# One transformer block: windowed, pooled and memory mixing, gated merge, MLP

A Trainium2 kernel in raw Bass, and a series of changes to it. Each change is traced through the code, then its result is given.

The kernel walks 2048 rows in four blocks of 512, with one instruction stream per engine and explicit semaphores between the streams. The sync queue loads weight pieces into two `stage` slots; ACT writes each piece's rounded half to `w_hi`, the Vector queue writes the remainder to `w_lo`, and `hi_done` and `lo_done` count those steps. PE forms each weight product from three matmuls in the four `ring` banks of PSUM, where `tile_done` counts finished tiles and `emptied` counts the tiles taken out of each bank. The other PSUM banks, from `ATT` on, hold attention scores, transposes and norm sums. Pool computes running window sums, merges the branch terms into `resid`, takes reciprocal roots and stores the output rows.

## The inputs

The reference program's inputs, by name, type and shape:

~~~text
x: float32 [1, 2048, 1024]
mem: float32 [1, 256, 1024]
norm_mix_g: float32 [1, 1024]
norm_mem_g: float32 [1, 1024]
w_in: float32 [1, 1024, 1792]
attn_sinks: float32 [1, 8]
w_pool: float32 [1, 4, 128, 128]
pool_scale: float32 [1, 512]
w_mem_kv: float32 [1, 1024, 1024]
w_branch_attn: float32 [1, 512, 1024]
w_branch_pool: float32 [1, 512, 1024]
w_branch_mem: float32 [1, 512, 1024]
w_gate: float32 [1, 1024, 3072]
b_gate: float32 [1, 3072]
w_out: float32 [1, 1024, 1024]
norm_mlp_g: float32 [1, 1024]
w_up: float32 [1, 1024, 4096]
w_down: float32 [1, 4096, 1024]
norm_final_g: float32 [1024]
~~~

## The kernel

This version passes the check below. Parts that the changes do not touch are left out, as marked.

~~~python
import concourse.bass as bass
from concourse import mybir
from concourse.alu_op_type import AluOpType as ALU
F32 = mybir.dt.float32
F32R = mybir.dt.float32r
ACT = mybir.ActivationFunctionType
AX_X = mybir.AxisListType.X
P = 128
D = 1024
KT = D // P
SEQ = 2048
TB = 512
NBLK = SEQ // TB
TT = TB // P
CHUNK = 64
HD = 64
NQ = 8
NKV = 2
WIN_KEYS = 3 * CHUNK
GROUPS = 4
POOL_WINDOWS = (2, 4, 8, 16)
PAD = 16
NXH = 4
NMEM = 256
MT = NMEM // P
DFF = 4 * D
EPS = 1e-6
FAR = 1e30
PC = 256
ATT_SCALE = HD ** -0.5
MEM_SCALE = P ** -0.5
SLOPES = [2.0 ** (-8.0 * (h + 1) / NQ) for h in range(NQ)]
W_KV, W_Q, W_U, W_X, W_POOL = 0, 1, 3, 5, 7
W_GATE0, W_MERGE, W_OUT, W_MLP = 8, 16, 32, 36
PIECES = 68
PIECES0 = 4
G_K, G_V, G_Q, G_VT, G_UX, G_POOL = 0, 1, 2, 6, 8, 16
G_GATE0, G_MERGE, G_OUT, G_MLP, G_NEXT, G_FIN = 20, 36, 68, 84, 148, 156
TILES = 164
G0_MEM, G0_X, G0_KV, TILES0 = 0, 4, 12, 20
ATT = 4
def build(nc, a, out):
    off = [16512]
    def at(name, shape, dt, offset):
        return nc.alloc_sbuf_tensor_at(name, shape, dt, offset=offset)
    def sb(name, shape, dt=F32):
        size = 4
        for s in shape[1:]:
            size *= s
        t = at(name, shape, dt, off[0])
        off[0] += (size + 31) // 32 * 32
        return t
    KB = 1024
# ... lines 54 to 122 left out
    PM_MIX, PM_MLP, PM_MEM, PM_BG, PM_PS = 0, 8, 16, 24, 48
    ps = nc.alloc_psum_tensor("ps", [P, 8, 512], F32)
    def sem(name):
        return nc.alloc_semaphore(name)
# ... lines 127 to 175 left out
    def kp(w):
        return w.rearrange("(k p) n -> p k n", p=P)
# ... lines 178 to 186 left out
    def per_row(t, n, m):
        return t[:, 0:n].rearrange("p (h o) -> p h o", o=1).broadcast_to([P, n, m])
    def by_head(t, slot, tile, paired):
        if paired:
            return t[:, slot, :, tile * P:(tile + 1) * P].rearrange("p k (g c) -> p k g c", g=NKV)
        return t[:, slot, :, :].rearrange("p k (g c) -> p k g c", g=NKV)[:, :, :, tile * HD:(tile + 1) * HD]
    block = nc.Block()
    with block:
        @block.sync
        def _(sp):
            sp.dma_start(mem_tm[:], a["mem"][0].rearrange("(t p) n -> p t n", p=P)).then_inc(mem_ld, 16)
            for r0, n, name in ((PM_MIX, 8, "norm_mix_g"), (PM_MLP, 8, "norm_mlp_g"), (PM_MEM, 8, "norm_mem_g"),
                                (PM_BG, 24, "b_gate"), (PM_PS, 4, "pool_scale")):
                sp.dma_start(rows[r0:r0 + n, :], a[name][0].rearrange("(r c) -> r c", c=P)).then_inc(row_ld, 16)
            sp.dma_start(x_tm[:], x_rows[:, 0:TT, :]).then_inc(x_ld, 16)
            sp.dma_start(sink[:], a["attn_sinks"][0:1, :].broadcast_to([P, NQ])).then_inc(const_ld, 16)
            sp.dma_start(g_fin[:], a["norm_final_g"].rearrange("(o n) -> o n", o=1).broadcast_to([P, D]))\
                .then_inc(const_ld, 16)
            def load(slot, src, value=None, kt=KT, dst=None):
                if value is not None:
                    sp.wait_ge(lo_done, value)
                half = kt // 2
                if dst is None:
                    dst = (stage[:, slot, 0:half, :], stage[:, slot, half:kt, :])
                    src = (src[:, 0:half, :], src[:, half:kt, :])
                for to, part in zip(dst, src):
                    sp.dma_start(to, part).then_inc(w_ld[slot], 16)
            for n in range(PIECES0):
                load(n % 2, w_mkv[:, :, n * PC:(n + 1) * PC], n - 1 if n >= 2 else None)
            def load_q(n, value):
                load((W_Q + n) % 2, [w_q[:, :, g, n * 128:(n + 1) * 128] for g in range(NKV)], value,
                     dst=[stage[:, (W_Q + n) % 2, :, g * 128:(g + 1) * 128] for g in range(NKV)])
            with sp.Fori(0, NBLK) as b:
                lo0 = sp.snap(b * PIECES + (PIECES0 - 1))
                t0 = sp.snap(b * TILES + TILES0)
                row_q = sp.snap(b * TT)
                row_n = sp.snap(((b + 1) % NBLK) * TT)
                load(0, w_inv[:, :, 2 * PC:3 * PC], lo0)
                for n in range(2):
                    load_q(n, lo0 + (W_Q + n))
                for n in range(W_U, W_POOL):
                    load(n % 2, w_inv[:, :, n * PC:(n + 1) * PC], lo0 + n)
                load(1, [w_poolv[:, 0:2, :], w_poolv[:, 2:4, :]], lo0 + W_POOL,
                     dst=[stage[:, 1, k, :].rearrange("p (g c) -> p g c", g=2) for k in range(2)])
                for j in range(4):
                    load(0, w_gate[:, :, j * PC:(j + 1) * PC], lo0 + (W_GATE0 + 2 * j))
                    load(1, w_br[0][:, :, j * PC:(j + 1) * PC], lo0 + (W_GATE0 + 2 * j + 1), kt=4)
                for j in range(4):
                    cols = slice(j * PC, (j + 1) * PC)
                    base = lo0 + (W_MERGE + 4 * j)
                    load(0, w_gate[:, :, D + j * PC:D + (j + 1) * PC], base)
                    load(1, w_gate[:, :, 2 * D + j * PC:2 * D + (j + 1) * PC], base + 1)
                    load(0, w_br[1][:, :, cols], base + 2, kt=4)
                    load(1, w_br[2][:, :, cols], base + 3, kt=4)
                for j in range(4):
                    load(j % 2, w_outv[:, :, j * PC:(j + 1) * PC], lo0 + (W_OUT + j))
                    sp.wait_ge(tile_done, t0 + (G_MERGE if j < 2 else G_OUT + 4 * (j - 2) + 2))
                    sp.wait_ge(x_ld, 16)
                    sp.dma_start(xres[:, j % 2], x_rows[:, bass.ds(row_q, TT), j * PC:(j + 1) * PC])\
                        .then_inc(xres_ld[j % 2], 16)
                sp.wait_ge(tile_done, t0 + G_OUT)
                sp.wait_ge(x_ld, 16)
                sp.dma_start(x_tm[:], x_rows[:, bass.ds(row_n, TT), :]).then_inc(x_ld, 16)
                with sp.Fori(0, 4) as c:
                    base = sp.snap(lo0 + (c * 8 + W_MLP))
                    f0 = sp.snap(c * D)
                    k0 = sp.snap(c * KT)
                    for i in range(4):
                        fi = sp.snap(f0 + i * PC)
                        load(i % 2, w_upv[:, :, bass.ds(fi, PC)], base + i)
                    for i in range(4):
                        load(i % 2, w_downv[:, bass.ds(k0, KT), i * PC:(i + 1) * PC], base + (4 + i))
            load(0, w_inv[:, :, 2 * PC:3 * PC], NBLK * PIECES + PIECES0 - 1)
            load_q(0, NBLK * PIECES + PIECES0)
            for s in range(2):
                sp.wait_ge(w_ld[s], 32 * ((PIECES0 + NBLK * PIECES) // 2 + 1))
        @block.scalar
        def _(act):
            def op(*args, **kw):
                return nc.scalar.activation(*args, **kw)
            def split(slot, loads, before, kt=KT, query=False):
                act.wait_ge(w_ld[slot], loads)
                if before is not None:
                    act.wait_ge(tile_done, before)
                if query:
                    for t in range(2):
                        last = op(by_head(w_hi, slot, t, True), by_head(stage, slot, t, False), ACT.Copy)
                    last.then_inc(hi_done, 1)
                    return
                op(w_hi[:, slot, 0:kt, :], stage[:, slot, 0:kt, :], ACT.Copy).then_inc(hi_done, 1)
            def row_sums(src, t, value):
                if value is not None:
                    act.wait_ge(sums, value)
                op(sq[:].rearrange("p a n -> p (a n)"), src[:, t, :], ACT.Square,
                   accum_out=ssum[:, t:t + 1]).then_inc(sums, 1)
# ... lines 282 to 286 left out
            for k in range(KT):
                act.wait_ge(tile_done, G0_MEM + k // 2 + 1)
                op(m_hi[:, k, :], ring[:, k // 2, (k % 2) * NMEM:(k % 2 + 1) * NMEM], ACT.Copy,
                   scale=par[:, PM_MEM + k:PM_MEM + k + 1]).then_inc(half_hi, 1)
            act.wait_ge(x_ld, 16)
            act.wait_ge(var_rdy, 1)
            for t in range(TT):
# ... lines 294 to 299 left out
            for n in range(PIECES0):
                if n >= 1:
                    split((n + 1) % 2, 32 * ((n + 1) // 2 + 1), G0_KV + 2 * n)
                for z in range(2):
                    q = G0_KV + 2 * n + z
                    act.wait_ge(tile_done, q + 1)
                    dst = mem_k[:, 2 * n + z, :] if n < 2 else mem_v[:, z, (n - 2) * PC:(n - 1) * PC]
                    op(dst, ring[:, q % 4, 0:PC], ACT.Copy).then_inc(emptied[q % 4], 1)
            split(1, 32 * 3, TILES0, query=True)
            with act.Fori(0, NBLK) as b:
# ... lines 310 to 315 left out
                def hi(n, before, kt=KT, query=False):
                    split(n % 2, ld0 + 32 * (n // 2), t0 + before, kt, query)
                def copy(dst, q, src=None):
                    act.wait_ge(tile_done, t0 + (q + 1))
                    op(dst, ring[:, q % 4, :] if src is None else src, ACT.Copy).then_inc(emptied[q % 4], 1)
# ... lines 321 to 425 left out
                with act.Fori(0, 4) as c:
# ... lines 427 to 429 left out
                    for i in range(4):
                        split(1 - i % 2, ldc + 32 * ((i + 1) // 2), qc + 2 * i)
                        for z in range(2):
                            t = 2 * i + z
                            act.wait_ge(u_sq, uc + t - 1 if t >= 2 else uc)
                            act.wait_ge(tile_done, qc + (t + 1))
                            op(temp[:, z, :], ring[:, t % 4, :], ACT.Relu).then_inc(relu_rdy, 1)
# ... lines 437 to 445 left out
                for t in range(TT):
                    for z in range(2):
                        q = G_FIN + 2 * t + z
                        act.wait_ge(fsq, b8 + (2 * t + z))
                        act.wait_ge(tile_done, t0 + (q + 1))
                        op(sq[:, z, :], ring[:, q % 4, :], ACT.Square, accum_out=fsum[:, t, z:z + 1]).then_inc(fsq, 1)
        @block.vector
        def _(dve):
            v = nc.vector
            def low(slot, value, kt=KT, query=False):
                dve.wait_ge(hi_done, value)
                if query:
                    for t in range(2):
                        last = v.tensor_tensor(by_head(w_lo, slot, t, True), by_head(stage, slot, t, False),
                                               by_head(w_hi, slot, t, True).bitcast(F32), ALU.subtract)
                    last.then_inc(lo_done, 1)
                    return
                v.tensor_tensor(w_lo[:, slot, 0:kt, :], stage[:, slot, 0:kt, :], w_hi[:, slot, 0:kt, :].bitcast(F32),
                                ALU.subtract).then_inc(lo_done, 1)
# ... lines 465 to 476 left out
            v.memset(dist0[0:CHUNK, 0:CHUNK], FAR).then_inc(d, 1)
            dve.wait_ge(const_ld, 32)
            v.tensor_scalar(sink8[:], sink[:], 1.0 / ATT_SCALE, None, ALU.mult).then_inc(d, 1)
            v.tensor_scalar(g_fin[:], g_fin[:], float(D) ** 0.5, None, ALU.mult).then_inc(d, 1)
            dve.wait_ge(misc_done, 1)
            v.tensor_copy(par[:], ps[:, 6, 0:52]).then_inc(d, 1)
            dve.wait_ge(d, 11)
            v.tensor_scalar(half_bg[:], par[:, PM_BG:PM_BG + 24], 0.5, None, ALU.mult).then_inc(par_rdy, 1)
            def norm_rows(tm, nt, done, before):
                dve.wait_ge(sums, done)
                v.tensor_scalar(svar[:, 0:nt], ssum[:, 0:nt], D * EPS, None, ALU.add).then_inc(var_rdy, 1)
                dve.wait_ge(rms_rdy, before + 1)
                for t in range(nt):
                    last = v.tensor_scalar(tm[:, t, :], tm[:, t, :], srs[:, t:t + 1], float(D) ** 0.5,
                                           ALU.mult, ALU.mult)
                last.then_inc(xn_rdy, 1)
            def low_rows(k, src, g0, dst, hi_src, value, sem_):
                dve.wait_ge(half_hi, value)
                return v.scalar_tensor_tensor(out=dst, in0=src, scalar=par[:, g0 + k:g0 + k + 1],
                                              in1=hi_src.bitcast(F32), op0=ALU.mult, op1=ALU.subtract)\
                    .then_inc(sem_, 1)
            norm_rows(mem_tm, MT, MT, 0)
            low(0, 1)
            for k in range(KT):
                low_rows(k, ring[:, k // 2, (k % 2) * NMEM:(k % 2 + 1) * NMEM], PM_MEM, m_lo[:, k, :], m_hi[:, k, :],
                         k // 2 * 2 + 2, emptied[k // 2] if k % 2 else d)
            norm_rows(x_tm, TT, MT + TT, 1)
            low(1, 2)
            for k in range(KT):
                low_rows(k, ring[:, k % 4, :], PM_MIX, h_lo[:, k, :], h_hi[:, k, :], KT + k + 1, emptied[k % 4])
            for n in range(1, PIECES0 + 1):
                low((n + 1) % 2, n + 2, query=n == PIECES0)
            d0 = 15
            D_BLK = 35
            with dve.Fori(0, NBLK) as b:
                t0 = dve.snap(b * TILES + TILES0)
                e0 = dve.snap(b * (TILES // 4) + TILES0 // 4)
                b8 = dve.snap(b * 8)
                att0 = dve.snap(b * 24)
                p0 = dve.snap(b * PIECES + PIECES0)
                dd = dve.snap(b * D_BLK + d0)
                step = [0]
                def chained(ins):
                    ins.then_inc(d, 1)
                    step[0] += 1
                    dve.wait_ge(d, dd + step[0])
                def lo(n, kt=KT, query=False):
                    low(n % 2, p0 + (n + 1), kt, query)
                lo(W_Q + 1, query=True)
                lo(W_U)
                for i in range(TT):
# ... lines 528 to 537 left out
                    chained(v.tensor_tensor(mx2[:], mx[:], sink8[:], ALU.max))
                    chained(v.tensor_scalar(nb[:], mx2[:], -ATT_SCALE, None, ALU.mult))
                    v.tensor_tensor(sn[:], sink[:], nb[:], ALU.add).then_inc(nb_rdy, 1)
                    if i == 0:
                        v.tensor_copy(dist0[:], dist[:]).then_inc(d, 1)
                        step[0] += 1
                    lo(n + 1, kt=2 if n + 1 == W_POOL else KT)
                    dve.wait_ge(ex_done, b8 + (i + 1))
                    chained(v.tensor_tensor(den2[:], den[:], es[:], ALU.add))
                    chained(v.reciprocal(rd[:], den2[:]))
                    v.tensor_tensor(scores[:], scores[:], per_row(rd, NQ, WIN_KEYS), ALU.mult).then_inc(p_rdy, 1)
                    dve.wait_ge(y_hi_done, b8 + (i + 1))
                    v.tensor_tensor(y0_lo[:, :, i * P:(i + 1) * P], ps[:, ATT, :].rearrange("p (t n) -> p t n", n=P),
                                    y0_hi[:, :, i * P:(i + 1) * P].bitcast(F32), ALU.subtract).then_inc(y_done, 1)
                lo(W_GATE0)
                dve.wait_ge(win, b * 10 + 11)
                chained(v.tensor_tensor(head[:], win_sum[:, :, PAD:2 * PAD], inv_cnt[:], ALU.mult))
                for g, w in enumerate(POOL_WINDOWS):
                    v.scalar_tensor_tensor(out=win_sum[:, g, PAD:], in0=win_sum[:, g, PAD:], scalar=1.0 / w,
                                           in1=u_pad[:, g, PAD:], op0=ALU.mult, op1=ALU.subtract)
                    last = v.memset(inv_cnt[:, g, :], 1.0 / w)
                chained(last)
                v.tensor_tensor(win_sum[:, :, PAD:2 * PAD], head[:], u_pad[:, :, PAD:2 * PAD], ALU.subtract)\
                    .then_inc(pooled, 1)
                for g in range(GROUPS):
                    dve.wait_ge(pooled_hi, b * 4 + (g + 1))
                    v.tensor_tensor(y1_lo[:, g, :], win_sum[:, g, PAD:], y1_hi[:, g, :].bitcast(F32), ALU.subtract)\
                        .then_inc(pooled_lo, 1)
                for g in range(GROUPS):
                    low_rows(g, ring[:, g, :], PM_PS, y1_lo[:, g, :], y1_hi[:, g, :],
                             b * 12 + (2 * KT + g + 1), emptied[g])
                for j in range(4):
# ... lines 570 to 573 left out
                    lo(W_GATE0 + 2 * j + 1, kt=4)
                    dve.wait_ge(ex_done, b8 + (j + 5))
                    chained(v.reciprocal(rd[:, 0:NXH], den[:, 0:NXH]))
                    v.tensor_tensor(m_scores[:], m_scores[:], per_row(rd, NXH, NMEM), ALU.mult).then_inc(p_rdy, 1)
                    lo(W_GATE0 + 2 * j + 2)
                    for z in range(2):
                        q = G_GATE0 + 4 * j + 2 + z
                        dve.wait_ge(emptied[z], e0 + (q // 4 + 1))
                        dve.wait_ge(tile_done, t0 + (q + 1))
                        v.scalar_tensor_tensor(out=resid[:, 2 * j + z, :], in0=temp[:, z, :], scalar=1.0,
                                               in1=ring[:, 2 + z, :], op0=ALU.add, op1=ALU.mult)\
                            .then_inc(emptied[2 + z], 1)
                    dve.wait_ge(y_hi_done, b8 + (j + 5))
                    v.tensor_tensor(y2_lo[:, :, j * P:(j + 1) * P], ps[:, ATT, :].rearrange("p (t n) -> p t n", n=P),
                                    y2_hi[:, :, j * P:(j + 1) * P].bitcast(F32), ALU.subtract).then_inc(y_done, 1)
                with dve.Fori(0, 4) as j:
                    qj = dve.snap(t0 + (j * 8 + G_MERGE))
# ... lines 591 to 595 left out
                    for g in range(2):
                        for z in range(2):
                            dve.wait_ge(emptied[2 * g + z], ej + 1)
                            dve.wait_ge(tile_done, qj + (4 + 2 * g + z + 1))
                            v.scalar_tensor_tensor(out=temp[:, 2 * g + z, :], in0=temp[:, 2 * g + z, :], scalar=1.0,
# ... lines 601 to 604 left out
                for m in range(KT):
                    dve.wait_ge(mrg_hi, b8 + (m + 1))
                    v.scalar_tensor_tensor(out=h_lo[:, m, :], in0=resid[:, m, :], scalar=0.5,
                                           in1=h_hi[:, m, :].bitcast(F32), op0=ALU.mult, op1=ALU.subtract)\
                        .then_inc(mrg_lo, 1)
                for j in range(4):
                    lo(W_OUT + 1 + j)
                    for z in range(2):
                        m = 2 * j + z
                        q = G_OUT + 4 * j + 2 + z
                        dve.wait_ge(emptied[z], e0 + (q // 4 + 1))
                        dve.wait_ge(tile_done, t0 + (q + 1))
                        v.tensor_tensor(resid[:, m, :], resid[:, m, :], ring[:, 2 + z, :], ALU.add)\
                            .then_inc(emptied[2 + z], 1)
                dve.wait_ge(misc_done, b * 2 + 2)
                v.tensor_scalar(fvar[:], ps[:, ATT, 0:TT], D * EPS, None, ALU.add).then_inc(nvar_rdy, 1)
                dve.wait_ge(nrms_rdy, b + 1)
                for t in range(TT):
# ... lines 623 to 626 left out
                for k in range(KT + 2):
# ... lines 628 to 631 left out
                    if k < KT:
                        if k >= 4:
                            dve.wait_ge(hm_lo, b8 + (k - 3))
                        v.scalar_tensor_tensor(out=temp[:, k % 4, :], in0=resid[:, k, :],
                                               scalar=par[:, PM_MLP + k:PM_MLP + k + 1], in1=ps[:, ATT + 1, :],
                                               op0=ALU.mult, op1=ALU.mult).then_inc(hm_full, 1)
                norm_rows(x_tm, TT, b * 4 + (MT + 2 * TT), b + 2)
                with dve.Fori(0, 4) as c:
# ... lines 640 to 652 left out
                    for i in range(4):
                        low(1 - i % 2, pc + (i + 6))
                        for z in range(2):
                            t = 8 + 2 * i + z
                            dve.wait_ge(tile_done, qc + (t + 1))
                            v.tensor_tensor(resid[:, 2 * i + z, :], resid[:, 2 * i + z, :], ring[:, t % 4, :],
                                            ALU.add).then_inc(emptied[t % 4], 1)
                for k in range(KT):
                    low_rows(k, ring[:, k % 4, :], PM_MIX, h_lo[:, k, :], h_hi[:, k, :],
                             b * 12 + (2 * KT + 4 + k + 1), emptied[k % 4])
                lo(PIECES + 1, query=True)
                for t in range(TT):
                    dve.wait_ge(fsq, b8 + (2 * t + 2))
                    v.tensor_scalar(fvar[:, t:t + 1], fsum[:, t, 0:1], fsum[:, t, 1:2], D * EPS, ALU.add, ALU.add)\
                        .then_inc(fvar_rdy, 1)
# ... lines 668 to 676 left out
        def _(pool):
            g_ = nc.gpsimd
            g_.memset(ident[:], 0.0).then_inc(win, 1)
            g_.memset(ones[:], 1.0)
            g_.memset(m_half[:], -0.5)
# ... lines 682 to 684 left out
            g_.iota(dist0[:], [[-1, WIN_KEYS]], base=CHUNK, channel_multiplier=1,
                    allow_small_or_imprecise_dtypes=True)
            g_.iota(pos[:], [[1, PAD]], base=1, channel_multiplier=0, allow_small_or_imprecise_dtypes=True)
            pool.wait_ge(win, 1)
            g_.affine_select(out=ident[:], in_=ident[:], compare_op=ALU.not_equal, fill=1.0, base=0,
                             pattern=[[-1, P]], channel_multiplier=1).then_inc(setup, 1)
            def power(dst, src, n, wait_sem, value, done):
                pool.wait_ge(wait_sem, value)
                g_.tensor_tensor(dst, src, m_half[:, 0:n], ALU.pow).then_inc(done, 1)
            power(srs[:, 0:MT], svar[:, 0:MT], MT, var_rdy, 1, rms_rdy)
            power(srs[:], svar[:], TT, var_rdy, 2, rms_rdy)
            with pool.Fori(0, NBLK) as b:
                t0 = pool.snap(b * TILES + TILES0)
                e0 = pool.snap(b * (TILES // 4) + TILES0 // 4)
                b8 = pool.snap(b * 8)
                b16 = pool.snap(b * 16)
                w0 = pool.snap(b * 10 + 1)
                for z in range(4):
                    pool.wait_ge(emptied[z], e0 + (G_UX // 4 + 1))
                steps = 0
                for g in range(GROUPS):
                    src = u_pad[:, g, :]
                    for s in range(g + 1):
                        dst = win_sum[:, g, :] if (g - s) % 2 == 0 else win_tmp[:]
                        sh, first = 2 ** s, 2 ** (s + 1) - 1
                        if steps:
                            pool.wait_ge(win, w0 + steps)
                        g_.tensor_tensor(dst[:, first:], src[:, first:], src[:, first - sh:PAD + TB - sh], ALU.add)\
                            .then_inc(win, 1)
                        steps += 1
                        src = dst
                for j in range(4):
                    ej = e0 + (j * 2 + G_MERGE // 4)
                    sj = b16 + j * 4
                    for g in range(2):
                        for z in range(2):
                            if g:
                                pool.wait_ge(sum_rdy, sj + (z + 1))
                            else:
                                pool.wait_ge(emptied[2 + z], e0 + G_MERGE // 4)
                            pool.wait_ge(emptied[2 * g + z], ej + 2)
                            dst = resid[:, 2 * j + z, :]
                            g_.tensor_tensor(dst, dst, temp[:, 2 * g + z, :], ALU.add).then_inc(sum_rdy, 1)
                for m in range(KT):
                    pool.wait_ge(sq_rdy, b8 + (m + 1))
                    if m == 1:
                        g_.tensor_tensor(sq_sum[:], sq[:, 0, :], sq[:, 1, :], ALU.add).then_inc(sq_add, 2)
                    elif m > 1:
                        pool.wait_ge(sq_add, b8 + m)
                        g_.tensor_tensor(sq_sum[:], sq_sum[:], sq[:, m % 2, :], ALU.add).then_inc(sq_add, 1)
                power(frs[:], fvar[:], TT, nvar_rdy, b + 1, nrms_rdy)
                power(srs[:], svar[:], TT, var_rdy, b + 3, rms_rdy)
                for t in range(TT):
                    power(frs[:, t:t + 1], fvar[:, t:t + 1], 1, fvar_rdy, b * 4 + (t + 1), frms_rdy)
                    for z in range(2):
                        q = G_FIN + 2 * t + z
                        pool.wait_ge(emptied[q % 4], e0 + (q // 4 + 1))
                    pool.dma_start(out_rows[:, bass.ds(b * TT + t, 1), :].rearrange("p t n -> p (t n)"), out_tm[:, t % 2, :])\
                        .then_inc(out_st[t % 2], 16)
            for s in range(2):
                pool.wait_ge(out_st[s], 32 * NBLK)
        @block.tensor
        def _(pe):
            mm = nc.tensor.matmul
            def product(dst, wh, wl, xh, xl, first, last):
                mm(dst, wh, xh, start=first, stop=False)
                mm(dst, wh, xl, start=False, stop=False)
                return mm(dst, wl, xh, start=False, stop=last)
            def transpose(dst, src, n=P):
                return nc.tensor.transpose(dst, src, ident[0:n, 0:n])
            pe.wait_ge(setup, 1)
# ... lines 756 to 786 left out
            with pe.Fori(0, NBLK) as b:
# ... lines 788 to 790 left out
                p0 = pe.snap(b * PIECES + PIECES0)
                def gemm(slot, z, bank, xh, xl, kt=KT, ready=None):
                    for k in range(kt):
                        if ready is not None:
                            ready(k)
                        wh, wl = w_hi[:, slot, k, z * P:(z + 1) * P], w_lo[:, slot, k, z * P:(z + 1) * P]
                        last = product(ring[:, bank, :], wh, wl, xh[:, k, :], xl[:, k, :], k == 0, k == kt - 1)
                    last.then_inc(tile_done, 1)
                def piece(n, q0, xh, xl, kt=KT, ready=None):
                    pe.wait_ge(lo_done, p0 + (n + 1))
                    for z in range(2):
                        q = q0 + z
                        pe.wait_ge(emptied[q % 4], e0 + q // 4)
                        gemm(n % 2, z, q % 4, xh, xl, kt, ready if z == 0 else None)
                piece(W_KV, G_K, h_hi, h_lo, ready=lambda k: pe.wait_ge(emptied[k % 4], e0 + k // 4 - 3))
                for n in range(2):
                    piece(W_Q + n, G_Q + 2 * n, h_hi, h_lo)
                pe.wait_ge(emptied[G_V], e0 + 1)
                for z in range(2):
                    pe.wait_ge(emptied[G_VT % 4 + z], e0 + G_VT // 4)
                for t in range(TT):
                    last = transpose(ring[:, G_VT % 4, t * P:(t + 1) * P], v_pad[:, t * P:(t + 1) * P])
                last.then_inc(tile_done, 1)
                transpose(ring[0:CHUNK, G_VT % 4 + 1, 0:P], v_pad[:, TB:TB + CHUNK]).then_inc(tile_done, 1)
                for i in range(TT):
                    if i == 0:
                        for q in range(G_Q, G_Q + 4):
                            pe.wait_ge(emptied[q % 4], e0 + (q // 4 + 1))
                    pe.wait_ge(y_done, b8 + i)
                    for h in range(NQ):
                        g, t = h // 4, h % 4
# ... lines 822 to 825 left out
                    piece(W_U + i, G_UX + 2 * i, h_hi, h_lo)
                    pe.wait_ge(p_rdy, b8 + (i + 1))
                    for h in range(NQ):
                        transpose(ps[:, ATT + h // 4, (h % 4) * P:(h % 4 + 1) * P], scores[:, h, 0:P])
                    for h in range(NQ):
                        last = transpose(ps[0:HD, ATT + 2 + h // 4, (h % 4) * P:(h % 4 + 1) * P], scores[:, h, P:])
                    last.then_inc(att_done, 1)
                    pe.wait_ge(pt_rdy, b8 + (i + 1))
                    if i == 0:
                        for z in range(2):
                            pe.wait_ge(emptied[G_VT % 4 + z], e0 + (G_VT // 4 + 1))
                    for h in range(NQ):
                        g = h // 4
# ... lines 839 to 843 left out
                for g in range(GROUPS):
                    pe.wait_ge(pooled_lo, b * 4 + (g + 1))
                    pe.wait_ge(emptied[g], e0 + G_POOL // 4)
                    c = slice((g % 2) * P, (g % 2 + 1) * P)
                    product(ring[:, g, :], w_hi[:, 1, g // 2, c], w_lo[:, 1, g // 2, c],
                            y1_hi[:, g, :], y1_lo[:, g, :], True, True).then_inc(tile_done, 1)
                for j in range(4):
                    n, q = W_GATE0 + 2 * j, G_GATE0 + 4 * j
                    pe.wait_ge(y_done, b8 + (j + 4))
                    for h in range(NXH):
                        if j == 0:
                            pe.wait_ge(emptied[h], e0 + ((G_UX + 4) // 4 + 1))
                        last = mm(ps[:, ATT + h // 2, (h % 2) * NMEM:(h % 2 + 1) * NMEM],
                                  q_mem[:, h, j * P:(j + 1) * P], mem_k[:, h, :], start=True, stop=True)
                    last.then_inc(att_done, 1)
                    piece(n, q, h_hi, h_lo)
                    pe.wait_ge(p_rdy, b8 + (j + 5))
                    for h in range(NXH):
                        for t in range(MT):
                            c = (h % 2) * MT + t
                            last = transpose(ps[:, ATT + 2 + h // 2, c * P:(c + 1) * P],
                                             m_scores[:, h, t * P:(t + 1) * P])
                    last.then_inc(att_done, 1)
                    piece(n + 1, q + 2, y0_hi, y0_lo, kt=4)
                    pe.wait_ge(pt_rdy, b8 + (j + 5))
                    for h in range(NXH):
                        for t in range(MT):
                            last = mm(ps[:, ATT, h * P:(h + 1) * P], mem_v[:, t, h * P:(h + 1) * P], m_pt[:, h, t, :],
                                      start=t == 0, stop=t == MT - 1)
                    last.then_inc(att_done, 1)
                with pe.Fori(0, 4) as j:
                    ej = pe.snap(e0 + (j * 2 + G_MERGE // 4))
                    pj = pe.snap(p0 + (j * 4 + W_MERGE))
                    for r, (xh, xl, kt) in enumerate(((h_hi, h_lo, KT), (h_hi, h_lo, KT),
                                                      (y1_hi, y1_lo, 4), (y2_hi, y2_lo, 4))):
                        pe.wait_ge(lo_done, pj + (r + 1))
                        if r == 3:
                            pe.wait_ge(y_done, b8 + 8)
                        for z in range(2):
                            bank = (2 * r + z) % 4
                            pe.wait_ge(emptied[bank], ej + r // 2)
                            gemm(r % 2, z, bank, xh, xl, kt)
                for j in range(4):
                    pe.wait_ge(xres_ld[j % 2], b * 32 + (16 * (j // 2) + 16))
                    for z in range(2):
                        q = G_OUT + 4 * j + z
                        pe.wait_ge(emptied[z], e0 + q // 4)
                        for t in range(TT):
                            last = transpose(ring[:, z, t * P:(t + 1) * P], xres[:, j % 2, t, z * P:(z + 1) * P])
                        last.then_inc(tile_done, 1)
                    piece(W_OUT + j, G_OUT + 4 * j + 2, h_hi, h_lo,
                          ready=(lambda k: pe.wait_ge(mrg_lo, b8 + (k + 1))) if j == 0 else None)
                pe.wait_ge(sq_add, b8 + 8)
                for t in range(TT):
                    last = mm(ps[:, ATT, t:t + 1], sq_sum[:, t * P:(t + 1) * P], ones[:, 0:1], start=True, stop=True)
                last.then_inc(misc_done, 1)
                pe.wait_ge(diag_rdy, b + 1)
                mm(ps[:, ATT + 1, :], ones[:], sq[:, 0, :], start=True, stop=True).then_inc(misc_done, 1)
                with pe.Fori(0, 4) as c:
                    ec = pe.snap(e0 + (c * 4 + G_MLP // 4))
                    pc = pe.snap(p0 + (c * 8 + W_MLP))
                    for half, (xh, xl) in enumerate(((h_hi, h_lo), (u_hi, u_lo))):
                        for i in range(4):
                            pe.wait_ge(lo_done, pc + (4 * half + i + 1))
                            for z in range(2):
# ... lines 909 to 911 left out
                                if i == 0 and z == 0:
                                    ready = (lambda k: pe.wait_ge(hm_lo, b8 + (k + 1))) if half == 0 else \
                                        (lambda k: pe.wait_ge(emptied[k % 4], ec + (k // 4 + 1)))
                                gemm(i % 2, z, t % 4, xh, xl, KT, ready)
                pe.wait_ge(xn_rdy, b + 3)
                for k in range(KT):
                    q = G_NEXT + k
                    pe.wait_ge(emptied[q % 4], e0 + q // 4)
                    for t in range(TT):
                        last = transpose(ring[:, q % 4, t * P:(t + 1) * P], x_tm[:, t, k * P:(k + 1) * P])
                    last.then_inc(tile_done, 1)
                for t in range(TT):
                    for z in range(2):
                        q = G_FIN + 2 * t + z
                        pe.wait_ge(emptied[q % 4], e0 + q // 4)
                        for k in range(4):
                            last = transpose(ring[:, q % 4, k * P:(k + 1) * P],
                                             resid[:, 4 * z + k, t * P:(t + 1) * P])
                        last.then_inc(tile_done, 1)
_INS = ["x", "mem", "norm_mix_g", "norm_mem_g", "w_in", "attn_sinks", "w_pool", "pool_scale", "w_mem_kv",
        "w_branch_attn", "w_branch_pool", "w_branch_mem", "w_gate", "b_gate", "w_out", "norm_mlp_g", "w_up",
        "w_down", "norm_final_g"]
def kernel(**inputs):
# ... lines 935 to 939 left out
    for name in _INS:
        arrays[f"in_{name}"] = np.ascontiguousarray(inputs[name])
        aps[name] = nc.dram_tensor(f"in_{name}", arrays[f"in_{name}"].shape, F32, kind="ExternalInput").ap()
    out = nc.dram_tensor("out", (1, SEQ, D), F32, kind="ExternalOutput").ap()
# ... lines 944 to 947 left out
~~~

## The check

Each version is built for the chip and then run in the instruction-level simulator with its race detector on. The run must end, and the outputs must be finite and agree with the reference within bounds. A version can fail by a data race (a PSUM bank conflict among them), a semaphore race, a deadlock, NaN or inf, wrong values, a read of memory that it has not written, or a refusal by the build. The simulator fills memory that was never written with NaN and refuses most reads of bytes that still belong to an earlier tile.

## Change 1, to the kernel above

This one passes the check and is taken as given; a later change starts from it.

~~~diff
--- before.py
+++ after.py
@@ -231,13 +231,15 @@
                 for j in range(4):
                     load(0, w_gate[:, :, j * PC:(j + 1) * PC], lo0 + (W_GATE0 + 2 * j))
                     load(1, w_br[0][:, :, j * PC:(j + 1) * PC], lo0 + (W_GATE0 + 2 * j + 1), kt=4)
-                for j in range(4):
-                    cols = slice(j * PC, (j + 1) * PC)
-                    base = lo0 + (W_MERGE + 4 * j)
-                    load(0, w_gate[:, :, D + j * PC:D + (j + 1) * PC], base)
-                    load(1, w_gate[:, :, 2 * D + j * PC:2 * D + (j + 1) * PC], base + 1)
-                    load(0, w_br[1][:, :, cols], base + 2, kt=4)
-                    load(1, w_br[2][:, :, cols], base + 3, kt=4)
+                with sp.Fori(0, 4) as j:
+                    c0 = sp.snap(j * PC)
+                    c1 = sp.snap(c0 + D)
+                    c2 = sp.snap(c0 + 2 * D)
+                    base = sp.snap(lo0 + (j * 4 + W_MERGE))
+                    load(0, w_gate[:, :, bass.ds(c1, PC)], base)
+                    load(1, w_gate[:, :, bass.ds(c2, PC)], base + 1)
+                    load(0, w_br[1][:, :, bass.ds(c2 - 2 * D, PC)], base + 2, kt=4)
+                    load(1, w_br[2][:, :, bass.ds(c2 - 2 * D, PC)], base + 3, kt=4)
                 for j in range(4):
                     load(j % 2, w_outv[:, :, j * PC:(j + 1) * PC], lo0 + (W_OUT + j))
                     sp.wait_ge(tile_done, t0 + (G_MERGE if j < 2 else G_OUT + 4 * (j - 2) + 2))
@@ -697,7 +699,6 @@
                 t0 = pool.snap(b * TILES + TILES0)
                 e0 = pool.snap(b * (TILES // 4) + TILES0 // 4)
                 b8 = pool.snap(b * 8)
-                b16 = pool.snap(b * 16)
                 w0 = pool.snap(b * 10 + 1)
                 for z in range(4):
                     pool.wait_ge(emptied[z], e0 + (G_UX // 4 + 1))
@@ -713,9 +714,10 @@
                             .then_inc(win, 1)
                         steps += 1
                         src = dst
-                for j in range(4):
-                    ej = e0 + (j * 2 + G_MERGE // 4)
-                    sj = b16 + j * 4
+                with pool.Fori(0, 4) as j:
+                    ej = pool.snap(e0 + (j * 2 + G_MERGE // 4))
+                    sj = pool.snap(b * 16 + j * 4)
+                    m = (pool.snap(j * 2), pool.snap(j * 2 + KT))
                     for g in range(2):
                         for z in range(2):
                             if g:
@@ -723,13 +725,13 @@
                             else:
                                 pool.wait_ge(emptied[2 + z], e0 + G_MERGE // 4)
                             pool.wait_ge(emptied[2 * g + z], ej + 2)
-                            dst = resid[:, 2 * j + z, :]
+                            dst = resid[:, bass.ds(m[g] - KT * g + z, 1), :].rearrange("p a n -> p (a n)")
                             g_.tensor_tensor(dst, dst, temp[:, 2 * g + z, :], ALU.add).then_inc(sum_rdy, 1)
                 for m in range(KT):
                     pool.wait_ge(sq_rdy, b8 + (m + 1))
-                    if m == 1:
-                        g_.tensor_tensor(sq_sum[:], sq[:, 0, :], sq[:, 1, :], ALU.add).then_inc(sq_add, 2)
-                    elif m > 1:
+                    if m == 0:
+                        g_.tensor_copy(sq_sum[:], sq[:, 0, :]).then_inc(sq_add, 1)
+                    else:
                         pool.wait_ge(sq_add, b8 + m)
                         g_.tensor_tensor(sq_sum[:], sq_sum[:], sq[:, m % 2, :], ALU.add).then_inc(sq_add, 1)
                 power(frs[:], fvar[:], TT, nvar_rdy, b + 1, nrms_rdy)
@@ -871,14 +873,13 @@
                             last = mm(ps[:, ATT, h * P:(h + 1) * P], mem_v[:, t, h * P:(h + 1) * P], m_pt[:, h, t, :],
                                       start=t == 0, stop=t == MT - 1)
                     last.then_inc(att_done, 1)
+                pe.wait_ge(y_done, b8 + 8)
                 with pe.Fori(0, 4) as j:
                     ej = pe.snap(e0 + (j * 2 + G_MERGE // 4))
                     pj = pe.snap(p0 + (j * 4 + W_MERGE))
                     for r, (xh, xl, kt) in enumerate(((h_hi, h_lo, KT), (h_hi, h_lo, KT),
                                                       (y1_hi, y1_lo, 4), (y2_hi, y2_lo, 4))):
                         pe.wait_ge(lo_done, pj + (r + 1))
-                        if r == 3:
-                            pe.wait_ge(y_done, b8 + 8)
                         for z in range(2):
                             bank = (2 * r + z) % 4
                             pe.wait_ge(emptied[bank], ej + r // 2)
~~~

## Change 2, on top of change 1

~~~diff
--- before.py
+++ after.py
@@ -238,12 +238,11 @@
                     base = sp.snap(lo0 + (j * 4 + W_MERGE))
                     load(0, w_gate[:, :, bass.ds(c1, PC)], base)
                     load(1, w_gate[:, :, bass.ds(c2, PC)], base + 1)
-                    load(0, w_br[1][:, :, bass.ds(c2 - 2 * D, PC)], base + 2, kt=4)
-                    load(1, w_br[2][:, :, bass.ds(c2 - 2 * D, PC)], base + 3, kt=4)
+                    load(0, w_br[1][:, :, bass.ds(c0, PC)], base + 2, kt=4)
+                    load(1, w_br[2][:, :, bass.ds(c0, PC)], base + 3, kt=4)
                 for j in range(4):
                     load(j % 2, w_outv[:, :, j * PC:(j + 1) * PC], lo0 + (W_OUT + j))
                     sp.wait_ge(tile_done, t0 + (G_MERGE if j < 2 else G_OUT + 4 * (j - 2) + 2))
-                    sp.wait_ge(x_ld, 16)
                     sp.dma_start(xres[:, j % 2], x_rows[:, bass.ds(row_q, TT), j * PC:(j + 1) * PC])\
                         .then_inc(xres_ld[j % 2], 16)
                 sp.wait_ge(tile_done, t0 + G_OUT)
@@ -729,9 +728,9 @@
                             g_.tensor_tensor(dst, dst, temp[:, 2 * g + z, :], ALU.add).then_inc(sum_rdy, 1)
                 for m in range(KT):
                     pool.wait_ge(sq_rdy, b8 + (m + 1))
-                    if m == 0:
-                        g_.tensor_copy(sq_sum[:], sq[:, 0, :]).then_inc(sq_add, 1)
-                    else:
+                    if m == 1:
+                        g_.tensor_tensor(sq_sum[:], sq[:, 0, :], sq[:, 1, :], ALU.add).then_inc(sq_add, 2)
+                    elif m > 1:
                         pool.wait_ge(sq_add, b8 + m)
                         g_.tensor_tensor(sq_sum[:], sq_sum[:], sq[:, m % 2, :], ALU.add).then_inc(sq_add, 1)
                 power(frs[:], fvar[:], TT, nvar_rdy, b + 1, nrms_rdy)
@@ -873,13 +872,14 @@
                             last = mm(ps[:, ATT, h * P:(h + 1) * P], mem_v[:, t, h * P:(h + 1) * P], m_pt[:, h, t, :],
                                       start=t == 0, stop=t == MT - 1)
                     last.then_inc(att_done, 1)
-                pe.wait_ge(y_done, b8 + 8)
                 with pe.Fori(0, 4) as j:
                     ej = pe.snap(e0 + (j * 2 + G_MERGE // 4))
                     pj = pe.snap(p0 + (j * 4 + W_MERGE))
                     for r, (xh, xl, kt) in enumerate(((h_hi, h_lo, KT), (h_hi, h_lo, KT),
                                                       (y1_hi, y1_lo, 4), (y2_hi, y2_lo, 4))):
                         pe.wait_ge(lo_done, pj + (r + 1))
+                        if r == 3:
+                            pe.wait_ge(y_done, b8 + 8)
                         for z in range(2):
                             bank = (2 * r + z) % 4
                             pe.wait_ge(emptied[bank], ej + r // 2)
~~~

The branch weight loads index with `c0`, the `x_ld` wait before each `xres` load goes, `sq_sum` again starts from a two-slot add, and the `y_done` wait returns to `r == 3`. Two things are to be checked: whether the remaining `tile_done` wait orders each `xres` load after earlier users of its bytes, and whether `y_done` covers every `y2_hi` and `y2_lo` read.

At j = 2 the `xres` load waits for `tile_done` at t0 + 70, which counts tiles 68 and 69, the transposes that read slot 0. At j = 3 it waits for t0 + 74, which counts tiles 72 and 73 on slot 1. At j = 0 and 1 it waits for t0 + 36, past every tile of the preceding block. The dropped wait at 16 named only the first `x_tm` load. That load is still covered: PE's piece `W_Q` needs `lo_done` at 6 in block 0, the sixth `low` needs `hi_done` at 6, and `split(1, 32 * 3, TILES0, query=True)` follows ACT's own `act.wait_ge(x_ld, 16)`. Matmuls complete in program order (the Trainium skill, page "TensorE: Matmul & The Clock Gate"), so tile 35 lies behind all of this.

In the printed code `y2_hi` and `y2_lo` are matmul operands only at r = 3, where the wait precedes both `gemm` calls in every trip. `b8 + 8` counts four `y0_lo` and four `y2_lo` subtracts. The last subtract itself reads `y2_hi` after `y_hi_done` at `b8 + 8`, so both buffers are complete.

Verdict: it passes the check.

Result: the version passed the check.

## Change 3, on top of change 2

~~~diff
--- before.py
+++ after.py
@@ -205,6 +205,8 @@
             def load(slot, src, value=None, kt=KT, dst=None):
                 if value is not None:
                     sp.wait_ge(lo_done, value)
+                if callable(src):
+                    src = src()
                 half = kt // 2
                 if dst is None:
                     dst = (stage[:, slot, 0:half, :], stage[:, slot, half:kt, :])
@@ -238,11 +240,12 @@
                     base = sp.snap(lo0 + (j * 4 + W_MERGE))
                     load(0, w_gate[:, :, bass.ds(c1, PC)], base)
                     load(1, w_gate[:, :, bass.ds(c2, PC)], base + 1)
-                    load(0, w_br[1][:, :, bass.ds(c0, PC)], base + 2, kt=4)
-                    load(1, w_br[2][:, :, bass.ds(c0, PC)], base + 3, kt=4)
+                    load(0, lambda: w_br[1][:, :, bass.ds(sp.snap(j * PC), PC)], base + 2, kt=4)
+                    load(1, lambda: w_br[2][:, :, bass.ds(sp.snap(j * PC), PC)], base + 3, kt=4)
                 for j in range(4):
                     load(j % 2, w_outv[:, :, j * PC:(j + 1) * PC], lo0 + (W_OUT + j))
                     sp.wait_ge(tile_done, t0 + (G_MERGE if j < 2 else G_OUT + 4 * (j - 2) + 2))
+                    sp.wait_ge(x_ld, 16)
                     sp.dma_start(xres[:, j % 2], x_rows[:, bass.ds(row_q, TT), j * PC:(j + 1) * PC])\
                         .then_inc(xres_ld[j % 2], 16)
                 sp.wait_ge(tile_done, t0 + G_OUT)
@@ -551,7 +554,7 @@
                     v.tensor_tensor(y0_lo[:, :, i * P:(i + 1) * P], ps[:, ATT, :].rearrange("p (t n) -> p t n", n=P),
                                     y0_hi[:, :, i * P:(i + 1) * P].bitcast(F32), ALU.subtract).then_inc(y_done, 1)
                 lo(W_GATE0)
-                dve.wait_ge(win, b * 10 + 11)
+                dve.wait_ge(win, b * 10 + 10)
                 chained(v.tensor_tensor(head[:], win_sum[:, :, PAD:2 * PAD], inv_cnt[:], ALU.mult))
                 for g, w in enumerate(POOL_WINDOWS):
                     v.scalar_tensor_tensor(out=win_sum[:, g, PAD:], in0=win_sum[:, g, PAD:], scalar=1.0 / w,
@@ -716,7 +719,6 @@
                 with pool.Fori(0, 4) as j:
                     ej = pool.snap(e0 + (j * 2 + G_MERGE // 4))
                     sj = pool.snap(b * 16 + j * 4)
-                    m = (pool.snap(j * 2), pool.snap(j * 2 + KT))
                     for g in range(2):
                         for z in range(2):
                             if g:
@@ -724,7 +726,7 @@
                             else:
                                 pool.wait_ge(emptied[2 + z], e0 + G_MERGE // 4)
                             pool.wait_ge(emptied[2 * g + z], ej + 2)
-                            dst = resid[:, bass.ds(m[g] - KT * g + z, 1), :].rearrange("p a n -> p (a n)")
+                            dst = resid[:, bass.ds(pool.snap(j * 2) + z, 1), :].rearrange("p a n -> p (a n)")
                             g_.tensor_tensor(dst, dst, temp[:, 2 * g + z, :], ALU.add).then_inc(sum_rdy, 1)
                 for m in range(KT):
                     pool.wait_ge(sq_rdy, b8 + (m + 1))
~~~

Branch load offsets are snapped after the `lo_done` wait, Pool's `resid` index is snapped per add, the `x_ld` wait returns, and the Vector queue's `win` wait becomes `b * 10 + 10`. Two things are to be checked: whether that `win` value covers Pool's last add into `win_sum`, and whether each `resid` index equals `2 * j + z` in both passes over `g`.

`win` starts at 1 from Pool's `g_.memset(ident[:], 0.0).then_inc(win, 1)`. Each block then issues 1 + 2 + 3 + 4 = 10 adds with one increment each, so block b ends at b * 10 + 11. Before each add but the first, Pool waits for `w0 + steps`. For the tenth, steps is 9 and the value is b * 10 + 10.

The tenth add has g = 3 and s = 3. `(g - s) % 2 == 0` selects `win_sum[:, 3, :]`, and `first` is 15, so it writes columns 15 onward from `win_tmp`. The Vector queue's `head` product reads `win_sum[:, :, PAD:2 * PAD]`, columns 16 to 31 of all four groups. Its wait at b * 10 + 10 is the value that releases Pool's tenth add. The read of group 3 and the write of the same columns can then run together, with nothing between them: a data race on `win_sum`.

The `resid` index is sound: `pool.snap(j * 2) + z` does not contain g and gives row 2j + z in both passes.

Verdict: it fails with a data race.

Result: the version failed with a data race.

~~~text
RaceCondition: Single-core race (core 0)
READ(win_sum_68) without proper synchronization with prior op WRITE(win_sum_68) which is Pool instruction #26, but this READ is only synchronized with Pool instructions through #25.
Prior Instruction I-2412 :  PL TensorTensor wait:S[win]>=R[Pool_tmp_2409] out=[dt.float32@win_sum_68_set+1599:[[2112, 128], [1, 513]]] in=[dt.float32@win_tmp_69_set+15:[[528, 128], [1, 513]], dt.float32@win_tmp_69_set+7:[[528, 128], [1, 513]]] op=AluOpType.add  update:S[win]++1
Current Instruction I-1717 : DVE TensorTensor wait:S[win]>=R[DVE_tmp_1714] out=[dt.float32@head_107_set:[[64, 128], [1, 64]]] in=[dt.float32@win_sum_68_set+16:[[2112, 128], [528, 4], [1, 16]], dt.float32@inv_cnt_105_set:[[64, 128], [1, 64]]] op=AluOpType.mult  update:S[d]++1
~~~

## Change 4, on top of change 2

~~~diff
--- before.py
+++ after.py
@@ -238,11 +238,12 @@
                     base = sp.snap(lo0 + (j * 4 + W_MERGE))
                     load(0, w_gate[:, :, bass.ds(c1, PC)], base)
                     load(1, w_gate[:, :, bass.ds(c2, PC)], base + 1)
-                    load(0, w_br[1][:, :, bass.ds(c0, PC)], base + 2, kt=4)
-                    load(1, w_br[2][:, :, bass.ds(c0, PC)], base + 3, kt=4)
+                    load(0, w_br[1][:, :, bass.ds(c2 - 2 * D, PC)], base + 2, kt=4)
+                    load(1, w_br[2][:, :, bass.ds(c2 - 2 * D, PC)], base + 3, kt=4)
                 for j in range(4):
                     load(j % 2, w_outv[:, :, j * PC:(j + 1) * PC], lo0 + (W_OUT + j))
                     sp.wait_ge(tile_done, t0 + (G_MERGE if j < 2 else G_OUT + 4 * (j - 2) + 2))
+                    sp.wait_ge(x_ld, 16)
                     sp.dma_start(xres[:, j % 2], x_rows[:, bass.ds(row_q, TT), j * PC:(j + 1) * PC])\
                         .then_inc(xres_ld[j % 2], 16)
                 sp.wait_ge(tile_done, t0 + G_OUT)
@@ -713,18 +714,18 @@
                             .then_inc(win, 1)
                         steps += 1
                         src = dst
+                for z in range(2):
+                    pool.wait_ge(emptied[2 + z], e0 + G_MERGE // 4)
                 with pool.Fori(0, 4) as j:
                     ej = pool.snap(e0 + (j * 2 + G_MERGE // 4))
                     sj = pool.snap(b * 16 + j * 4)
-                    m = (pool.snap(j * 2), pool.snap(j * 2 + KT))
+                    m0 = pool.snap(j * 2)
                     for g in range(2):
                         for z in range(2):
+                            pool.wait_ge(emptied[2 * g + z], ej + 2)
                             if g:
                                 pool.wait_ge(sum_rdy, sj + (z + 1))
-                            else:
-                                pool.wait_ge(emptied[2 + z], e0 + G_MERGE // 4)
-                            pool.wait_ge(emptied[2 * g + z], ej + 2)
-                            dst = resid[:, bass.ds(m[g] - KT * g + z, 1), :].rearrange("p a n -> p (a n)")
+                            dst = resid[:, bass.ds(m0 + z, 1), :].rearrange("p a n -> p (a n)")
                             g_.tensor_tensor(dst, dst, temp[:, 2 * g + z, :], ALU.add).then_inc(sum_rdy, 1)
                 for m in range(KT):
                     pool.wait_ge(sq_rdy, b8 + (m + 1))
~~~

Pool's wait on `emptied[2 + z]` moves ahead of its merge loop, its two inner waits swap order, `m0` indexes `resid`, and the `c2 - 2 * D` offsets and `x_ld` wait return. Two things are to be checked: whether the hoisted waits cover every `resid` row the loop reads, and whether `sum_rdy` still orders the second add to each row after the first.

The value in the hoisted waits, `e0 + G_MERGE // 4`, is e0 + 9 and does not depend on j, so one wait on each semaphore holds for all four trips. The rows come from the Vector queue's gate loop, whose write to `resid[:, 2 * j + z, :]` raises `emptied[2 + z]`. With q = 22 + 4j + z, that write takes the count to e0 + 6 + j, so e0 + 9 includes j = 3. `emptied[2]` thus covers rows 0, 2, 4 and 6, and `emptied[3]` rows 1, 3, 5 and 7. The gate loop's printed waits do not name `sum_rdy`, so waiting earlier closes no circle.

The index `m0 + z` is 2j + z for both g. The add at g = 0 raises `sum_rdy` to sj + z + 1, and the add at g = 1 to the same row waits for exactly `sj + (z + 1)`. The two inner waits stand before one add with no Pool work between them, and both must hold before it starts, so their order does not matter.

`c2 - 2 * D` is c0, and `x_ld` has its 16 from the first `x_tm` load.

Verdict: it passes the check.

Result: the version passed the check.

## Change 5, on top of change 2

~~~diff
--- before.py
+++ after.py
@@ -205,6 +205,8 @@
             def load(slot, src, value=None, kt=KT, dst=None):
                 if value is not None:
                     sp.wait_ge(lo_done, value)
+                if callable(src):
+                    src = src()
                 half = kt // 2
                 if dst is None:
                     dst = (stage[:, slot, 0:half, :], stage[:, slot, half:kt, :])
@@ -238,11 +240,12 @@
                     base = sp.snap(lo0 + (j * 4 + W_MERGE))
                     load(0, w_gate[:, :, bass.ds(c1, PC)], base)
                     load(1, w_gate[:, :, bass.ds(c2, PC)], base + 1)
-                    load(0, w_br[1][:, :, bass.ds(c0, PC)], base + 2, kt=4)
-                    load(1, w_br[2][:, :, bass.ds(c0, PC)], base + 3, kt=4)
+                    load(0, lambda: w_br[1][:, :, bass.ds(sp.snap(j * PC), PC)], base + 2, kt=4)
+                    load(1, lambda: w_br[2][:, :, bass.ds(sp.snap(j * PC), PC)], base + 3, kt=4)
                 for j in range(4):
                     load(j % 2, w_outv[:, :, j * PC:(j + 1) * PC], lo0 + (W_OUT + j))
                     sp.wait_ge(tile_done, t0 + (G_MERGE if j < 2 else G_OUT + 4 * (j - 2) + 2))
+                    sp.wait_ge(x_ld, 16)
                     sp.dma_start(xres[:, j % 2], x_rows[:, bass.ds(row_q, TT), j * PC:(j + 1) * PC])\
                         .then_inc(xres_ld[j % 2], 16)
                 sp.wait_ge(tile_done, t0 + G_OUT)
@@ -716,7 +719,6 @@
                 with pool.Fori(0, 4) as j:
                     ej = pool.snap(e0 + (j * 2 + G_MERGE // 4))
                     sj = pool.snap(b * 16 + j * 4)
-                    m = (pool.snap(j * 2), pool.snap(j * 2 + KT))
                     for g in range(2):
                         for z in range(2):
                             if g:
@@ -724,7 +726,7 @@
                             else:
                                 pool.wait_ge(emptied[2 + z], e0 + G_MERGE // 4)
                             pool.wait_ge(emptied[2 * g + z], ej + 2)
-                            dst = resid[:, bass.ds(m[g] - KT * g + z, 1), :].rearrange("p a n -> p (a n)")
+                            dst = resid[:, bass.ds(pool.snap(j * 2) + z, 1), :].rearrange("p a n -> p (a n)")
                             g_.tensor_tensor(dst, dst, temp[:, 2 * g + z, :], ALU.add).then_inc(sum_rdy, 1)
                 for m in range(KT):
                     pool.wait_ge(sq_rdy, b8 + (m + 1))
~~~

The branch weight loads take their column offset from a snap made after the `lo_done` wait, Pool snaps its `resid` index at each add, and the `x_ld` wait before `xres` loads returns. Two things are to be checked: whether the deferred snap gives `j * PC` for the current iteration, and whether `pool.snap(j * 2) + z` names the same `resid` row for both values of `g`.

`load` first executes `sp.wait_ge(lo_done, value)` and then calls `src()`, inside the same call. The name `j` is still the counter of `with sp.Fori(0, 4) as j:`, because the Python loop that reuses the name comes later. The snap is made on the sync queue, in the loop body and ahead of the two DMAs that use it, and the counter moves on only after the body. The offset is therefore j * PC: 0, 256, 512 and 768, the same columns that `c0` named. Both parts of one piece are sliced from one view, so they share the offset.

In Pool's loop, `pool.snap(j * 2) + z` contains no g. It gives rows 0 to 7 over four trips, and the replaced form gave 2j + KT - KT + z for g = 1, the same row. The second add to a row still waits for `sum_rdy` at sj + z + 1, the count left by the first.

The restored wait needs `x_ld` at 16, which the `x_tm` load at the head of the sync queue supplies without waiting for anything.

Verdict: it passes the check.

Result: the version passed the check.

## Change 6, on top of change 2

~~~diff
--- before.py
+++ after.py
@@ -238,11 +238,12 @@
                     base = sp.snap(lo0 + (j * 4 + W_MERGE))
                     load(0, w_gate[:, :, bass.ds(c1, PC)], base)
                     load(1, w_gate[:, :, bass.ds(c2, PC)], base + 1)
-                    load(0, w_br[1][:, :, bass.ds(c0, PC)], base + 2, kt=4)
-                    load(1, w_br[2][:, :, bass.ds(c0, PC)], base + 3, kt=4)
+                    load(0, w_br[1][:, :, bass.ds(c2 - 2 * D, PC)], base + 2, kt=4)
+                    load(1, w_br[2][:, :, bass.ds(c2 - 2 * D, PC)], base + 3, kt=4)
                 for j in range(4):
                     load(j % 2, w_outv[:, :, j * PC:(j + 1) * PC], lo0 + (W_OUT + j))
                     sp.wait_ge(tile_done, t0 + (G_MERGE if j < 2 else G_OUT + 4 * (j - 2) + 2))
+                    sp.wait_ge(x_ld, 16)
                     sp.dma_start(xres[:, j % 2], x_rows[:, bass.ds(row_q, TT), j * PC:(j + 1) * PC])\
                         .then_inc(xres_ld[j % 2], 16)
                 sp.wait_ge(tile_done, t0 + G_OUT)
@@ -500,7 +501,7 @@
             low(0, 1)
             for k in range(KT):
                 low_rows(k, ring[:, k // 2, (k % 2) * NMEM:(k % 2 + 1) * NMEM], PM_MEM, m_lo[:, k, :], m_hi[:, k, :],
-                         k // 2 * 2 + 2, emptied[k // 2] if k % 2 else d)
+                         k + 1, emptied[k // 2] if k % 2 else d)
             norm_rows(x_tm, TT, MT + TT, 1)
             low(1, 2)
             for k in range(KT):
~~~

In the memory-norm loop, `low_rows` now waits for `half_hi` at `k + 1` instead of `k // 2 * 2 + 2`; the `c2 - 2 * D` offsets and `x_ld` wait also return. Two things are to be checked: whether ACT and the Vector queue never access one `ring` bank at the same time, and whether `c2 - 2 * D` equals `j * PC` at both branch loads.

In the memory setup, `ring[:, k // 2, (k % 2) * NMEM:(k % 2 + 1) * NMEM]` puts two k in one bank: 256 columns of 4 bytes are 1 KiB, half of a 2 KiB bank. ACT reads both halves of bank 0, at k = 0 and k = 1. Each read waits for the same `tile_done` value, `G0_MEM + k // 2 + 1` = 1, and each raises `half_hi` by 1.

The Vector queue's `low_rows` at k = 0 now waits for `half_hi` at 1, which ACT's first read gives. It then reads the lower half of bank 0 while ACT may be reading the upper half for k = 1, and no semaphore orders these two. The bytes differ, yet both reads span all 128 partitions. The Trainium skill, page "PSUM — Partial Sum Buffer", states that two engines on one bank and quadrant collide, two reads included, and that colliding reads return wrong data. The race detector stops at bank 0, and a run on the chip could read wrong data there too.

The second place is sound: c2 is c0 + 2 * D, so `c2 - 2 * D` is j * PC at both branch loads.

Verdict: it fails with a data race.

Result: the version failed with a data race.

~~~text
PsumBankConflict: PSUM bank conflict (core 0): DVE READ(ps) and the earlier Activation READ(ps) both use PSUM bank 0, partitions 0-31, and nothing orders them: the earlier instruction is Activation instruction #5 and engine DVE is only synchronized with Activation instructions through #4. Two engines may not access one 2048-byte PSUM bank within the same 32-partition quadrant at the same time, reads included and whether or not their bytes overlap (here partitions 0-127 on Activation and 0-127 on DVE): the bank is one single-ported RAM per partition and the hardware does not arbitrate. On trn2 the NEFF runs to completion and NRT reports TRAINIUM_NC_ERROR_TYPE_PSUM_COLLISION (NRT_EXEC_COMPLETED_WITH_ERR, code 1004), a colliding read can return corrupted data and a colliding Activation or DVE write is mostly dropped; measured for every pairing of a PE write, an Activation read or write and a DVE read or write in one block, clean across quadrants and across banks. Order the two with a semaphore wait, or put them on different banks. (neuron-cc's scheduler fences such pairs, in a pass concourse does not run; Tile serializes the accesses to each PSUM bank.)
[cut]
~~~
